# A change to a kernel

A Trainium2 kernel in Tile for eight cores. Each change is traced through the code before it is run; then its result is given, and at the end why.

## The inputs

From the reference program:

~~~python
D_MODEL = 2048
BATCH = 1
SEQ = 256
DEPTH = 1
GRID_W = 64
N_MEM = 256
HEAD_DIM = 128
NA_HEADS = 8
NA_WIN_ROWS = 8
NA_WIN_COLS = 16
SG_GROUPS = 4
SG_CHUNK = 128
MEM_HEADS = 4
D_NA = NA_HEADS * HEAD_DIM
D_SG = SG_GROUPS * HEAD_DIM
D_MEM = MEM_HEADS * HEAD_DIM
D_MIX = D_NA + D_SG + D_MEM
D_IN = 3 * D_NA + 2 * D_SG + D_MEM
D_FF = 5632
EPS = 1e-6
NEG_INF = -1e30
kernel_name = "hybrid_natten_gmlp_memxattn_macaron"
_drawn_inputs = setup_float32
def setup_float32(seed: int = 0) -> dict:
    key = jax.random.key(0)
    ks = jax.random.split(key, 32)
    L = DEPTH
    def nrm(k, shape, scale):
        return jax.random.normal(k, shape, jnp.float32) * scale
    def gain(k, shape):
        return 1.0 + 0.05 * jax.random.normal(k, shape, jnp.float32)
    return {
        "x": nrm(ks[0], (BATCH, SEQ, D_MODEL), 1.0),
        "mem": nrm(ks[1], (BATCH, N_MEM, D_MODEL), 1.0),
        "ffn1_norm_pre": gain(ks[2], (L, D_MODEL)),
        "ffn1_w_gate_up": nrm(ks[3], (L, D_MODEL, 2 * D_FF), D_MODEL ** -0.5),
        "ffn1_w_down": nrm(ks[4], (L, D_FF, D_MODEL), D_FF ** -0.5),
        "ffn1_norm_post": gain(ks[5], (L, D_MODEL)),
        "mix_norm_pre": gain(ks[6], (L, D_MODEL)),
        "mem_norm": gain(ks[7], (L, D_MODEL)),
        "w_in": nrm(ks[8], (L, D_MODEL, D_IN), D_MODEL ** -0.5),
        "w_mem_kv": nrm(ks[9], (L, D_MODEL, 2 * D_MEM), D_MODEL ** -0.5),
        "na_rpb": nrm(ks[10], (L, NA_HEADS, 2 * NA_WIN_ROWS - 1, 2 * NA_WIN_COLS - 1), 0.1),
        "sg_ln_gain": gain(ks[11], (L, SG_GROUPS, HEAD_DIM)),
        "sg_ln_bias": nrm(ks[12], (L, SG_GROUPS, HEAD_DIM), 0.02),
        "sg_w_spatial": nrm(ks[13], (L, SG_GROUPS, SG_CHUNK, SG_CHUNK), SG_CHUNK ** -0.5),
        "sg_b_spatial": nrm(ks[14], (L, SG_GROUPS, SG_CHUNK), 0.02),
        "out_norm_na": gain(ks[15], (L, D_NA)),
        "out_norm_sg": gain(ks[16], (L, D_SG)),
        "out_norm_mem": gain(ks[17], (L, D_MEM)),
        "w_out": nrm(ks[18], (L, D_MIX, D_MODEL), D_MIX ** -0.5),
        "mix_norm_post": gain(ks[19], (L, D_MODEL)),
        "ffn2_norm_pre": gain(ks[20], (L, D_MODEL)),
        "ffn2_w_gate_up": nrm(ks[21], (L, D_MODEL, 2 * D_FF), D_MODEL ** -0.5),
        "ffn2_w_down": nrm(ks[22], (L, D_FF, D_MODEL), D_FF ** -0.5),
        "ffn2_norm_post": gain(ks[23], (L, D_MODEL)),
        "final_norm": gain(ks[24], (L, D_MODEL)),
    }
def setup_float32(seed=0):
    import zlib
    import numpy as np
    out = dict(_drawn_inputs(seed))
    spreads = {}
    factors = {'sg_ln_gain': 3.228,
     'sg_ln_bias': 8.0,
     'sg_b_spatial': 8.0,
     'out_norm_sg': 3.215,
     'out_norm_mem': 3.365,
     'ffn2_norm_post': 3.634}
    for name, (base, spread) in spreads.items():
        noise = np.random.default_rng([zlib.crc32(name.encode()), seed]).standard_normal(out[name].shape)
        drawn = base * np.exp(spread * noise) if base else spread * noise
        out[name] = __import__('jax').numpy.asarray(drawn.astype(out[name].dtype))
    for name, factor in factors.items():
        out[name] = (out[name] * factor).astype(out[name].dtype)
    return out
def setup_inputs():
    return {k: jnp.asarray(v).astype(jnp.bfloat16) for k, v in setup_float32(0).items()}
~~~

## The kernel

This version passes the check below.

~~~python
from concourse import bass, mybir
from concourse.replica_groups import get_cc_xor_peer_info
BF = mybir.dt.bfloat16
F32 = mybir.dt.float32
A = mybir.AluOpType
AF = mybir.ActivationFunctionType
AX = mybir.AxisListType
ALL = [list(range(8))]
D = 2048
KT = 16
EPS = 1e-6
NEG = -1e30
SCALE = 128 ** -0.5
def input_shard_spec():
    return {"w_mem_kv": (None, None, ("core_a", "core_b", "hbm"))}
class K:
    def __init__(self, tc, ins, out):
        self.tc, self.nc, self.ins, self.out = tc, tc.nc, ins, out
    def consts(self):
        nc, cp = self.nc, self.cp
        self.ident = cp.tile([128, 128], BF, name="ident")
        nc.gpsimd.memset(self.ident[:], 0.0)
        nc.gpsimd.affine_select(out=self.ident[:], in_=self.ident[:], compare_op=A.not_equal, fill=1.0,
                                base=0, pattern=[[-1, 128]], channel_multiplier=1)
        self.flip = cp.tile([128, 128], BF, name="flip")
        nc.gpsimd.memset(self.flip[:], 0.0)
        for s in (63, 191):
            nc.gpsimd.affine_select(out=self.flip[:], in_=self.flip[:], compare_op=A.not_equal, fill=1.0,
                                    base=-s, pattern=[[1, 128]], channel_multiplier=1)
        nc.gpsimd.memset(self.flip[0:64, 64:128], 0.0)
        nc.gpsimd.memset(self.flip[64:128, 0:64], 0.0)
        self.bd = cp.tile([128, 16, 8], F32, name="bd")
        nc.gpsimd.memset(self.bd[:], 1.0 / D)
        nc.gpsimd.affine_select(out=self.bd[:], in_=self.bd[:], compare_op=A.is_ge, fill=0.0,
                                base=0, pattern=[[-8, 16], [0, 8]], channel_multiplier=1)
        nc.gpsimd.affine_select(out=self.bd[:], in_=self.bd[:], compare_op=A.is_ge, fill=0.0,
                                base=7, pattern=[[8, 16], [0, 8]], channel_multiplier=-1)
        self.mhalf = cp.tile([128, 16], F32, name="mhalf")
        nc.gpsimd.memset(self.mhalf[:], -0.5)
        self.bd16 = cp.tile([128, 16], F32, name="bd16")
        nc.gpsimd.tensor_scalar(out=self.bd16[:], in0=self.bd[:, :, 0], scalar1=D / 8.0, scalar2=None, op0=A.mult)
        self.ones128 = cp.tile([128, 128], F32, name="ones128")
        nc.gpsimd.memset(self.ones128[:], 1.0)
        self.ones = cp.tile([128, 1], BF, name="ones")
        nc.gpsimd.memset(self.ones[:], 1.0)
    def warm(self, n):
        ps = self.pacc.tile([128, 4, 128], F32, name="acc")
        for _ in range(n):
            self.nc.tensor.matmul(ps[:], self.ident[:], self.ident[:].unsqueeze(1).broadcast_to([128, 4, 128]), start=True, stop=True)
    def load(self, us, out, in_):
        self.loads.append((us, out, in_))
    def pull(self, us, after=None):
        while self.loads and us > 0:
            t, o, i = self.loads.pop(0)
            us -= t
            d = self.nc.sync.dma_start(out=o, in_=i)
            if after is not None:
                self.tc.add_manual_dep(d.ins, after.ins.name, mybir.DependencyInfo(
                    mybir.DependencyClass.Sync, mybir.DependencyReason.DATA), reason="load behind exchange")
                after = None
    def pull_all(self, tile, after=None):
        n = max([i + 1 for i, (_, o, _) in enumerate(self.loads) if o.tensor is tile[:].tensor], default=0)
        self.pull(sum(l[0] for l in self.loads[:n]) - 0.01 if n else 0, after)
    def load_x(self):
        nc, cp, q = self.nc, self.cp, self.nc.sync
        self.rows = cp.tile([16, 128], BF, name="rows")
        self.xin = [self.xp.tile([128, D], BF, name="xin") for _ in range(2)]
        for lo, n in ((0, 512), (512, 512), (1024, 1024)):
            q.dma_start(out=self.xin[0][:, lo:lo + n], in_=self.ins["x"][0, 0:128, lo:lo + n])
            if lo == 0:
                q.dma_start(out=self.rows[0:16, :], in_=self.ins["ffn1_norm_pre"][0].rearrange("(k f) -> k f", f=128))
    def load_x1(self):
        for j in range(2):
            self.nc.sync.dma_start(out=self.xin[1][:, j * 1024:(j + 1) * 1024], in_=self.ins["x"][0, 128:256, j * 1024:(j + 1) * 1024])
    def load_small1(self):
        nc, cp, ins, pid, grp = self.nc, self.cp, self.ins, self.pid, self.grp
        q = nc.sync
        self.rows2 = cp.tile([64, 128], BF, name="rows2")
        nc.gpsimd.memset(self.rows2[:], 0.0)
        self.memr = []
        for hf in range(2):
            t = cp.tile([128, 256], BF, name=f"memr{hf}")
            self.load(0.2, t[:], ins["mem"][0, bass.ds(pid * 16 + hf * 128, 16), :].rearrange("t (c f) -> t c f", f=256))
            self.memr.append(t)
        self.load_gain("mem_norm")
        self.load(0.1, self.rows2[32:33, :], ins["out_norm_na"][0:1, bass.ds(pid * 128, 128)])
        self.load(0.1, self.rows2[33:34, :], ins["out_norm_sg"][0:1, bass.ds(grp * 128, 128)])
        self.load(0.1, self.rows2[34:35, :], ins["out_norm_mem"][0:1, bass.ds(grp * 128, 128)])
        for p, n in ((35, "sg_ln_gain"), (36, "sg_ln_bias")):
            self.load(0.1, self.rows2[p:p + 1, :], ins[n][0, bass.ds(grp, 1), :])
        self.xres = []
        for hf in range(2):
            t = cp.tile([128, 256], BF, name=f"xres{hf}")
            self.load(0.1, t[:], ins["x"][0, bass.ds(pid * 16 + hf * 128, 16), :].rearrange("t (c f) -> t c f", f=256))
            self.xres.append(t)
        self.load_gain("ffn1_norm_post")
        self.load_gain("mix_norm_pre")
    def load_gain(self, n):
        t = self.cp.tile([128, 256], BF, name={"final_norm": "g_mem_norm", "ffn2_norm_pre": "memr0", "ffn2_norm_post": "memr1"}.get(n, "g_" + n))
        a = self.ins[n][0, 0:1]
        self.load(0.2, t[:], bass.AP(a.tensor, 0, [[0, 16], [256, 8], [1, 256]]))
        self.g[n] = t
    def load_small2(self):
        nc, cp, ins, pid, grp = self.nc, self.cp, self.ins, self.pid, self.grp
        self.bsb = cp.tile([128, 128], BF, name="bsb")
        self.wsr = cp.tile([128, 128], BF, name="wsr")
        for t, n in ((self.bsb, "sg_b_spatial"),):
            self.load(0.18, t[:], ins[n][0, bass.ds(grp, 1), :].broadcast_to([128, 128]))
        self.load(0.18, self.wsr[:], ins["sg_w_spatial"][0, bass.ds(grp, 1), :, :].rearrange("o p q -> (o p) q"))
        self.bmr = []
        a = ins["na_rpb"][0, bass.ds(pid, 1), 0:1, 0:1]
        for hf in range(2):
            t = cp.tile([128, 4, 64], BF, name=f"bmr{hf}")
            for rr in range(2):
                r = hf * 2 + rr
                src = bass.AP(a.tensor, a.offset + ((7 - r) * 31 - 48), [[1, 64], [31, 4], [1, 64]])
                self.load(0.18, t[rr * 64:(rr + 1) * 64], src)
            self.bmr.append(t)
    def col_gains(self, rows, name):
        nc = self.nc
        n = rows.shape[0]
        ps = self.ptp.tile([128, n], BF, name="tp")
        nc.tensor.transpose(ps[:], rows[:], self.ident[0:n, 0:n])
        t = self.cp.tile([128, n], F32, name=name)
        nc.vector.tensor_copy(t[:], ps[:])
        return t
    def prep_w(self):
        nc, cp = self.nc, self.cp
        ps = self.ptp.tile([128, 128], BF, name="tp")
        nc.tensor.transpose(ps[:], self.wsr[:], self.ident[:])
        self.wsT = cp.tile([128, 128], BF, name="wsT")
        nc.scalar.copy(self.wsT[:], ps[:])
        yield
        ps = self.ptp.tile([128, 128], F32, name="tp")
        nc.tensor.matmul(ps[:], self.onesb[:], self.wsT[:], start=True, stop=True)
        self.sbias = cp.tile([128, 128], F32, name="sbias")
        nc.vector.scalar_tensor_tensor(out=self.sbias[:], in0=ps[:], scalar=self.gcol2[:, 36:37], in1=self.bsb[:], op0=A.mult, op1=A.add)
        yield
    def col_mask(self):
        nc = self.nc
        self.cm = self.cp.tile([128, 64], BF, name="cm")
        nc.gpsimd.memset(self.cm[:], 0.0)
        for rr in range(2):
            v = self.cm[rr * 64:(rr + 1) * 64]
            nc.gpsimd.affine_select(out=v[:, 16:64], in_=v[:, 16:64], compare_op=A.is_gt, fill=NEG,
                                    base=8 - 16, pattern=[[-1, 48]], channel_multiplier=1)
            nc.gpsimd.affine_select(out=v[:, 0:48], in_=v[:, 0:48], compare_op=A.is_ge, fill=NEG,
                                    base=8, pattern=[[1, 48]], channel_multiplier=-1)
    def rsqrt(self, dst, src, n=1):
        self.nc.gpsimd.tensor_tensor(out=dst, in0=src, in1=self.mhalf[:, 0:n], op=A.pow)
    def transpose_x(self, hf, xT, gcol):
        nc = self.nc
        x = self.xin[hf]
        for k4 in range(4):
            ps = self.pacc.tile([128, 4, 128], BF, name="acc")
            for kk in range(4):
                k = k4 * 4 + kk
                nc.tensor.transpose(ps[:, kk, :], x[:, k * 128:(k + 1) * 128], self.ident[:])
            o = xT[:, k4 * 4:k4 * 4 + 4, hf * 128:(hf + 1) * 128]
            if k4 != 1:
                nc.vector.tensor_tensor(out=o, in0=ps[:], in1=gcol[:, k4 * 4:k4 * 4 + 4].unsqueeze(2).broadcast_to([128, 4, 128]), op=A.mult)
            else:
                for kk in range(4):
                    k = k4 * 4 + kk
                    nc.scalar.activation(o[:, kk, :], ps[:, kk, :], AF.Copy, scale=gcol[:, k:k + 1])
    def tok_r(self, x):
        nc = self.nc
        ss = self.sm.tile([128, 4], F32, name="nss", bufs=2)
        for i in range(2):
            j = self.bp.tile([128, 8, 128], BF, name="part", bufs=3)
            nc.scalar.activation(j[:].rearrange("p a b -> p (a b)"), x[:, i * 1024:(i + 1) * 1024], AF.Square, accum_out=ss[:, i:i + 1])
        nc.vector.tensor_tensor(out=ss[:, 2:3], in0=ss[:, 0:1], in1=ss[:, 1:2], op=A.add)
        nc.vector.tensor_scalar(out=ss[:, 1:2], in0=ss[:, 2:3], scalar1=1.0 / D, scalar2=EPS, op0=A.mult, op1=A.add)
        self.rsqrt(ss[:, 2:3], ss[:, 1:2])
        return ss[:, 2:3]
    def bcast_r(self, r, rbc):
        nc = self.nc
        dg = self.sm.tile([128, 128], F32, name="dg")
        nc.vector.tensor_scalar(out=dg[:], in0=self.ident[:], scalar1=r, scalar2=None, op0=A.mult)
        ps = self.ptp.tile([128, 128], F32, name="tp")
        nc.tensor.matmul(ps[:], self.ones128[:], dg[:], start=True, stop=True)
        nc.vector.tensor_copy(rbc, ps[:])
    def load_gu(self, wgu_d, first):
        nc, pid = self.nc, self.pid
        wgu = self.wp.tile([128, 16, 2, 704], BF, name="wgu")
        if first:
            v = wgu_d[0].rearrange("(k p) (h f) -> p k h f", p=128, h=2)
        else:
            v = wgu_d[0].rearrange("(c p i) (h f) -> p c i h f", p=128, i=2, h=2)
        for k in range(16):
            vk = v[:, k] if first else v[:, k // 2, k % 2]
            self.load(1.04, wgu[:, k], vk[:, :, bass.ds(pid * 704, 704)])
        return wgu
    def load_wd(self, wd_d, wd=None):
        nc, pid = self.nc, self.pid
        if wd is None:
            wd = self.wp.tile([128, 6, 2048], BF, name="wd")
            nc.gpsimd.memset(wd[0:64, 5, :], 0.0)
        for j in range(5):
            self.load(1.59, wd[:, j, :], wd_d[0, bass.ds(pid * 704 + 64 + j * 128, 128), :])
        self.load(0.8, wd[64:128, 5, :], wd_d[0, bass.ds(pid * 704, 64), :])
        return wd
    def gu(self, wgu, xk, rbc, hT, hf):
        nc = self.nc
        bank = [self.pacc.tile([128, 4, 128], F32, name="acc") for _ in range(3)]
        place = [(0, 0), (0, 1), (0, 2), (0, 3), (2, 0), (2, 1), (1, 0), (1, 1), (1, 2), (1, 3), (2, 2)]
        first, last = {0: 0, 1: 6, 2: 4}, {0: 3, 1: 9, 2: 10}
        wf = wgu[:].rearrange("p k h f -> p k (h f)")
        def mm(k, n):
            b, q = place[n]
            nc.tensor.matmul(bank[b][:, q, :], wf[:, k, n * 128:(n + 1) * 128], xk(k),
                             start=(k == 0 and first[b] == n), stop=(k == 15 and last[b] == n))
        for k in range(12):
            for n in range(11):
                mm(k, n)
            yield
        for b in (0, 2, 1):
            for k in range(12, 16):
                for n in range(11):
                    if place[n][0] == b:
                        mm(k, n)
            if b:
                yield
        tok = slice(hf * 128, hf * 128 + 128)
        t = self.sm.tile([128, 6, 128], F32, name="gt")
        t2 = self.sm.tile([128, 5, 128], F32, name="gt2")
        s = self.sm.tile([128, 6, 128], F32, name="gs")
        def scale(o, i, n):
            nc.vector.tensor_tensor(out=o, in0=i, in1=rbc.unsqueeze(1).broadcast_to([128, n, 128]), op=A.mult)
        scale(t[:, 0:4, :], bank[0][:], 4)
        scale(t[:, 4:6, :], bank[2][:, 0:2, :], 2)
        nc.scalar.activation(s[0:64, 0:5, :], t[64:128, 0:5, :], AF.Silu)
        nc.scalar.activation(s[64:128, 0:5, :], t[0:64, 1:6, :], AF.Silu)
        nc.scalar.activation(s[64:128, 5, :], t[0:64, 0, :], AF.Silu)
        scale(t2[:, 0:4, :], bank[1][:], 4)
        scale(t2[:, 4:5, :], bank[2][:, 2:3, :], 1)
        nc.vector.tensor_tensor(out=hT[:, 0:5, tok], in0=s[:, 0:5, :], in1=t2[:], op=A.mult)
        nc.vector.tensor_tensor(out=hT[64:128, 5, tok], in0=s[64:128, 5, :], in1=t[64:128, 5, :], op=A.mult)
    def down(self, wd, hT, hf, sems):
        nc, cc = self.nc, self.cc
        wv = wd[:].rearrange("p j (c i f) -> p j i c f", c=8, i=2)
        recv = self.recv[hf]
        for i in range(2):
            part = self.bp.tile([128, 8, 128], BF, name="part", bufs=3)
            for q, c0, n in ((0, 0, 4), (1, 4, 2), (1, 6, 2)):
                ps = self.pacc.tile([128, n * 128], F32, name="acc")
                for j in range(6):
                    nc.tensor.matmul(ps[:], hT[:, j, hf * 128:(hf + 1) * 128], wv[:, j, i, c0:c0 + n, :], start=(j == 0), stop=(j == 5))
                    if j == 2 and n == 4:
                        yield
                o = part[:, c0:c0 + n, :].rearrange("p c f -> p (c f)")
                if c0 < 6:
                    nc.scalar.copy(o, ps[:])
                else:
                    self.ev = nc.vector.tensor_copy(o, ps[:])
                if c0 == 6:
                    inc = cc.remote_dma_broadcast_einops(recv[:, :, i, :], part[:], remote_sem=sems[i],
                                                         rearrange="R (S p) c f -> S (p c) R f")
                    cc.wait_inc(sems[i], inc, acquire=[recv[:, :, i, :]])
                yield
    def row_r(self, cols, w, ps=None):
        nc = self.nc
        more = ps is not None
        if not more:
            ps = self.ptp.tile([128, 1], F32, name="tp")
        for n, c in enumerate(cols):
            nc.tensor.matmul(ps[:], self.bd[:].rearrange("p a b -> p (a b)"), c, start=(n == 0 and not more), stop=(n == len(cols) - 1))
        t = self.sm.tile([128, 2], F32, name="rr", bufs=4)
        nc.vector.tensor_scalar(out=t[:, 0:1], in0=ps[:], scalar1=w ** -2, scalar2=EPS * w ** -2, op0=A.mult, op1=A.add)
        self.rsqrt(t[:, 1:2], t[:, 0:1])
        return t[:, 1:2]
    def pre_res(self, hres, gnext):
        t = self.cp.tile([128, 256], F32, name="hresg", bufs=2)
        self.nc.gpsimd.tensor_tensor(out=t[:], in0=hres[:], in1=gnext[:], op=A.mult)
        return t
    def mean_parts(self, fg, hres, sl, ss, c):
        nc = self.nc
        j = self.sm.tile([128, 256], F32, name="s", bufs=2)
        nc.vector.tensor_tensor_reduce(out=j[:, sl], in0=fg[:, sl], in1=hres[:, sl], scale=2.0, scalar=0.0,
                                       op0=A.mult, op1=A.add, accum_out=ss[:, c + 1:c + 2])
        j = self.sm.tile([128, 256], BF, name="junkd", bufs=2)
        nc.scalar.activation(j[:, sl], fg[:, sl], AF.Square, accum_out=ss[:, c:c + 1])
    def chain(self, src, gpost, gnext, hres, hresg, w, sems, dst, rdst, keep, final):
        nc, cc = self.nc, self.cc
        ss = self.sm.tile([128, 8], F32, name="css", bufs=2)
        fg = self.sm.tile([128, 256], F32, name="fg", bufs=2)
        fgp = self.sm.tile([128, 256], F32, name="fgp", bufs=2)
        kind, f = src
        junk = self.sm.tile([128, 256], BF, name="junkc", bufs=2)
        bd = self.bd[:].rearrange("p a b -> p (a b)")
        psr = None
        split = final and keep == 1
        for i in range(2 if kind == "sum" else 1):
            if kind == "sum":
                sl = slice(i * 128, i * 128 + 128)
                ps = self.pacc.tile([128, 128], F32, name="acc")
                for r in range(8):
                    nc.tensor.matmul(ps[:], self.ident[:], f[:, r, i, :], start=(r == 0), stop=(r == 7))
                if i:
                    psr = self.ptp.tile([128, 1], F32, name="tp")
                    nc.tensor.matmul(psr[:], bd, ss[:, 0:1], start=True, stop=False)
                fi = ps[:]
            else:
                sl, fi = slice(0, 256), f[:]
            nc.scalar.activation(junk[:, sl], fi, AF.Square, accum_out=ss[:, i:i + 1])
            nc.vector.tensor_tensor(out=fg[:, sl], in0=fi, in1=gpost[:, sl], op=A.mult)
            last = ss[:, i:i + 1]
            if split:
                self.mean_parts(fg, hres, slice(i * 128, i * 128 + 128), ss, 2 + 2 * i)
                if i == 0:
                    nc.vector.tensor_tensor(out=fgp[:, sl], in0=fg[:, sl], in1=gnext[:, sl], op=A.mult)
            yield
        r = self.row_r([last], w, psr)
        if final and not split:
            self.mean_parts(fg, hres, slice(0, 256), ss, 2)
        sl = slice(128 if split else 0, 256)
        nc.vector.tensor_tensor(out=fgp[:, sl], in0=fg[:, sl], in1=gnext[:, sl], op=A.mult)
        if final:
            yield
            ps = self.ptp.tile([128, 2], F32, name="tp")
            for c in (2, 4)[:1 + split]:
                nc.tensor.matmul(ps[:], bd, ss[:, c:c + 2], start=(c == 2), stop=(c == 2 + 2 * split))
            m = self.sm.tile([128, 8], F32, name="mh", bufs=2)
            yield
            nc.vector.scalar_tensor_tensor(out=m[:, 3:4], in0=ps[:, 1:2], scalar=r, in1=self.hsq[:, keep:keep + 1], op0=A.mult, op1=A.add)
            nc.vector.tensor_tensor(out=m[:, 2:3], in0=r, in1=r, op=A.mult)
            nc.vector.scalar_tensor_tensor(out=m[:, 4:5], in0=ps[:, 0:1], scalar=m[:, 2:3], in1=m[:, 3:4], op0=A.mult, op1=A.add)
            nc.vector.tensor_scalar(out=m[:, 5:6], in0=m[:, 4:5], scalar1=0.0, scalar2=EPS, op0=A.max, op1=A.add)
            self.rsqrt(m[:, 6:7], m[:, 5:6])
            hg = self.sm.tile([128, 256], F32, name="s", bufs=2)
            nc.vector.scalar_tensor_tensor(out=hg[:], in0=fgp[:], scalar=r, in1=hresg[:], op0=A.mult, op1=A.add)
            yield
            o = self.bp.tile([128, 256], BF, name="fin", bufs=2)
            nc.vector.tensor_scalar(out=o[:], in0=hg[:], scalar1=m[:, 6:7], scalar2=None, op0=A.mult)
            w = 128 // len(sems)
            for n, sem in enumerate(sems):
                p = slice(w * n, w * n + w)
                inc = cc.remote_dma_broadcast_einops(dst[p], o[p], remote_sem=sem, repeat="R p f -> S p R f")
                cc.wait_inc(sem, inc, acquire=[dst[p]])
            yield
            return
        yield
        h = self.cp.tile([128, 256], F32, name=keep, bufs=2)
        hg = self.sm.tile([128, 256], BF, name="hg", bufs=2)
        nc.vector.scalar_tensor_tensor(out=hg[:], in0=fgp[:], scalar=r, in1=hresg[:], op0=A.mult, op1=A.add)
        junk = self.sm.tile([128, 256], BF, name="junkc", bufs=2)
        yield
        snd = self.bp.tile([128, 16, 8, 2], BF, name="snd", bufs=2)
        self.transpose_send(hg, snd)
        inc = cc.remote_dma_broadcast_einops(dst[:], snd[:].rearrange("p t c i -> p (t c i)"), remote_sem=sems[0],
                                             repeat="R p f -> S p R f")
        cc.wait_inc(sems[0], inc, acquire=[dst[:]])
        yield
        nc.vector.scalar_tensor_tensor(out=h[:], in0=fg[:], scalar=r, in1=hres[:], op0=A.mult, op1=A.add)
        nc.scalar.activation(junk[:], h[:], AF.Square, accum_out=ss[:, 2:3])
        yield
        r2 = self.row_r([ss[:, 2:3]], 1.0)
        m16 = self.sm.tile([128, 16], F32, name="m16", bufs=2)
        nc.vector.tensor_scalar(out=m16[:], in0=self.bd16[:], scalar1=r2, scalar2=None, op0=A.mult)
        yield
        ps = self.ptp.tile([128, 16], F32, name="tp")
        nc.tensor.matmul(ps[:], self.ones128[:], m16[:], start=True, stop=True)
        r16 = self.bp.tile([128, 16], F32, name="r16", bufs=2)
        self.ev = nc.vector.tensor_copy(r16[:], ps[:])
        inc = cc.remote_dma_broadcast_einops(rdst, r16[:], remote_sem=sems[1], repeat="R p f -> S p R f")
        cc.wait_inc(sems[1], inc, acquire=[rdst])
        self.hout = h
        yield
    def load_mixer(self):
        nc, half, grp = self.nc, self.half, self.grp
        w = self.ins["w_in"][0].rearrange("(c p i) f -> p c i f", p=128, i=2)
        self.win = self.wp.tile([128, 3, 8, 256], BF, name="win")
        self.wgrp = self.wp.tile([128, 3, 8, 128], BF, name="wgrp")
        for t, n, offs in ((self.win, 256, (0, 1024, 2048)), (self.wgrp, 128, (3584, 3072, 4096))):
            for s, off in enumerate(offs):
                v = t[:, s].rearrange("p (c i) f -> p i c f", i=2)
                for i in range(2):
                    self.load(0.73, v[:, i], w[:, bass.ds(half * 4, 4), i, bass.ds(grp * n + off, n)])
    def load_wkv(self):
        wk = self.ins["w_mem_kv"][0].rearrange("(c p i) f -> p c (i f)", p=128, i=2)
        self.wkv = self.wp.tile([128, 16, 128], BF, name="wkv")
        for c in range(0, 8, 4):
            self.load(0.75, self.wkv[:, 2 * c:2 * c + 8].rearrange("p (c i) f -> p c (i f)", i=2), wk[:, c:c + 4])
    def load_wout(self):
        nc, pid = self.nc, self.pid
        w = self.ins["w_out"][0].rearrange("(k p) f -> p k f", p=128)
        self.wout = self.wp.tile([128, 16, 256], BF, name="wout")
        for k in range(0, 16, 4):
            self.load(0.79, self.wout[:, k:k + 4], w[:, k:k + 4, bass.ds(pid * 256, 256)])
    def mem_gather(self, hf, sem):
        nc, cc = self.nc, self.cc
        x = self.memr[hf]
        ss = self.sm.tile([128, 1], F32, name="mss", bufs=2)
        junk = self.sm.tile([128, 256], BF, name="junkc", bufs=2)
        nc.scalar.activation(junk[:], x[:], AF.Square, accum_out=ss[:])
        yield
        r = self.row_r([ss[:]], 1.0)
        xn = self.sm.tile([128, 256], BF, name="hg", bufs=2)
        nc.vector.scalar_tensor_tensor(out=xn[:], in0=x[:], scalar=r, in1=self.g["mem_norm"][:], op0=A.mult, op1=A.mult)
        yield
        snd = self.bp.tile([128, 16, 8, 2], BF, name="snd", bufs=2)
        self.transpose_send(xn, snd)
        dst = self.memg[hf]
        inc = cc.remote_dma_broadcast_einops(dst, snd[:].rearrange("p t c i -> p (t c i)"), remote_sem=sem,
                                             repeat="R p f -> S p R f")
        cc.wait_inc(sem, inc, acquire=[dst])
        yield
    def transpose_send(self, hg, snd):
        nc = self.nc
        for i in range(2):
            ps = self.ptp.tile([128, 16, 8], BF, name="tp")
            nc.tensor.transpose(ps[:].rearrange("p t c -> p (t c)"), hg[:].rearrange("p (f i) -> p i f", i=2)[:, i, :], self.ident[:])
            self.evt = (nc.vector.tensor_copy if i and self.split_copy else nc.scalar.copy)(snd[:, :, :, i], ps[:])
    def mem_kv(self, sem):
        nc, cc = self.nc, self.cc
        ps = self.pacc.tile([128, 2, 128], F32, name="acc")
        mk = [m.rearrange("p r (t k) -> p k (r t)", k=16) for m in self.memg]
        for hf in range(2):
            for k in range(16):
                nc.tensor.matmul(ps[:, hf, :], self.wkv[:, k, :], mk[hf][:, k, :], start=(k == 0), stop=(k == 15))
                if k % 8 == 7:
                    yield
        kv = self.bp.tile([128, 256], BF, name="fin", bufs=2)
        self.ev = nc.scalar.copy(kv[:], ps[:].rearrange("p a b -> p (a b)"))
        inc = cc.remote_dma_broadcast_einops(self.kvall[:], kv[:], remote_sem=sem, repeat="R p f -> S p R f")
        cc.wait_inc(sem, inc, acquire=[self.kvall[:]])
        yield
    def mem_v(self):
        nc = self.nc
        self.kmT = self.cp.tile([128, 256], BF, name="kmT")
        vT = self.sm.tile([128, 256], BF, name="vT")
        self.vm = self.cp.tile([128, 2, 128], BF, name="vm")
        nc.scalar.copy(self.kmT[:], self.kvall[:, bass.ds(self.grp, 1), :].rearrange("p o f -> p (o f)"))
        nc.scalar.copy(vT[:], self.kvall[:, bass.ds(self.grp + 4, 1), :].rearrange("p o f -> p (o f)"))
        yield
        ps = self.ptp.tile([128, 2, 128], BF, name="tp")
        for m in range(2):
            nc.tensor.transpose(ps[:, m, :], vT[:, m * 128:(m + 1) * 128], self.ident[:])
        nc.scalar.copy(self.vm[:], ps[:])
        yield
    def to_peer(self, n, dst, src):
        for arm in self.tc.SwitchCoreId([mybir.EngineType.Pool], n=128):
            peer = get_cc_xor_peer_info(arm.logical, 1)
            self.cc.remote_dma(dst, src(1 - arm.logical % 2), remote_sem=self.sem_p[n], pid=peer.peer_pid,
                               routing_id=peer.peer_routing_id, dma_engine_mask=0xFFFF)
        self.cc.wait_inc(self.sem_p[n], 16, acquire=[dst])
    def half_rows(self, hf):
        self.nc.vector.tensor_copy(self.xs[:, hf], self.xn1[:, hf].rearrange("p r (t k) -> p (r t) k", k=16)[:, :, bass.ds(self.half * 8, 8)])
    def factor(self, hf):
        j = self.sm.tile([128, 128], F32, name="dg")
        self.nc.vector.tensor_tensor_reduce(out=j[:], in0=self.rn1[:, hf].rearrange("p r t -> p (r t)"), in1=self.ident[:], scale=1.0,
                                            scalar=0.0, op0=A.mult, op1=A.add, accum_out=self.rc[:, hf:hf + 1])
    def proj_group(self, hf, parts):
        nc, xk = self.nc, self.xs[:, hf].rearrange("p t k -> p k t")
        if 0 in parts:
            self.psg = self.pacc.tile([128, 3, 128], F32, name="acc")
        for s in parts:
            for k in range(8):
                a, b = self.wgrp[:, s, k, :], xk[:, k, :]
                if s == 0:
                    a, b = b, a
                nc.tensor.matmul(self.psg[:, s, :], a, b, start=(k == 0), stop=(k == 7))
    def group_out(self, hf):
        nc, ps, x = self.nc, self.psg, self.gsnd
        rb = self.rn1[:, hf].rearrange("p r t -> p (r t)")
        nc.vector.tensor_scalar(out=x[:, hf, 0, :], in0=ps[:, 0, :], scalar1=self.rc[:, hf:hf + 1], scalar2=None, op0=A.mult)
        nc.vector.tensor_tensor(out=x[:, hf, 1, :], in0=ps[:, 1, :], in1=rb, op=A.mult)
        self.ev = nc.vector.scalar_tensor_tensor(out=x[:, hf, 2, :], in0=ps[:, 2, :], scalar=SCALE, in1=rb, op0=A.mult, op1=A.mult)
    def proj_qk(self, hf, s):
        nc, xk = self.nc, self.xs[:, hf].rearrange("p t k -> p k t")
        ps = self.psqk[hf, s] = self.pacc.tile([128, 2, 128], F32, name="acc")
        for h in range(2):
            for k in range(8):
                nc.tensor.matmul(ps[:, h, :], self.win[:, s, k, h * 128:h * 128 + 128], xk[:, k, :], start=(k == 0), stop=(k == 7))
    def qk_out(self, hf, s):
        rb = self.rn1[:, hf].rearrange("p r t -> p (r t)")
        self.ev = self.nc.vector.scalar_tensor_tensor(out=self.qksnd[:, :, s, hf, :], in0=self.psqk[hf, s][:], scalar=(SCALE, 1.0)[s],
                                                      in1=rb.unsqueeze(1).broadcast_to([128, 2, 128]), op0=A.mult, op1=A.mult)
    def proj_values(self, hf):
        nc, xk = self.nc, self.xs[:, hf].rearrange("p t k -> p k t")
        ps = self.pacc.tile([128, 256], F32, name="acc")
        for k in range(8):
            nc.tensor.matmul(ps[:], xk[:, k, :], self.win[:, 2, k, :], start=(k == 0), stop=(k == 7))
        self.ev = nc.scalar.activation(self.vsnd[:, :, hf, :], ps[:].rearrange("p (h f) -> p h f", h=2), AF.Copy, scale=self.rc[:, hf:hf + 1])
    def sum_qk(self):
        mine = self.qksnd[:, bass.ds(self.half, 1)].rearrange("p o s n t -> p (o s n t)")
        self.nc.vector.tensor_tensor(out=self.qkv[:, 0:2].rearrange("p s n t -> p (s n t)"), in0=mine,
                                     in1=self.qkrecv[:].rearrange("p s n t -> p (s n t)"), op=A.add)
    def sum_values(self):
        mine = self.vsnd[:, bass.ds(self.half, 1)].rearrange("p o n t -> p (o n t)")
        self.nc.vector.tensor_tensor(out=self.vh[:].rearrange("p n t -> p (n t)"), in0=mine, in1=self.vrecv[:].rearrange("p n t -> p (n t)"), op=A.add)
    def sum_group(self):
        nc = self.nc
        self.gs = self.sm.tile([128, 6, 128], F32, name="gs")
        self.uv = self.gs[:, 4:6].rearrange("p a b -> p (a b)")
        self.qm = self.sm.tile([128, 128], BF, name="qm")
        mine = self.gsnd[:, bass.ds(self.half, 1)].rearrange("p o s t -> p (o s) t")
        nc.vector.tensor_tensor(out=self.gs[:, 4:6], in0=mine[:, 0:2], in1=self.grecv[:, 0:2], op=A.add)
        nc.vector.tensor_tensor(out=self.qm[:], in0=mine[:, 2], in1=self.grecv[:, 2], op=A.add)
    def attn(self, slot):
        nc = self.nc
        ps = self.pacc.tile([128, 256], F32, name="acc")
        if slot < 2:
            nc.tensor.matmul(ps[:], self.flip[:], self.bmr[slot][:].rearrange("p a b -> p (a b)"), start=True, stop=False)
            nc.tensor.matmul(ps[:].rearrange("p (a b) -> p a b", b=64), self.ident[:], self.cm[:].unsqueeze(1).broadcast_to([128, 4, 64]),
                             start=False, stop=False)
            yield
            nc.tensor.matmul(ps[:], self.qkv[:, 0, slot, :], self.qkv[:, 1].rearrange("p a b -> p (a b)"), start=False, stop=True)
            v, gcol = self.vh[:], 32
        else:
            nc.tensor.matmul(ps[:], self.qm[:], self.kmT[:], start=True, stop=True)
            v, gcol = self.vm[:], 34
        st = self.sm.tile([128, 4], F32, name="st", bufs=2)
        nc.vector.tensor_reduce(out=st[:, 0:1], in_=ps[:], axis=AX.X, op=A.max, negate=True)
        p = self.sm.tile([128, 256], BF, name="p", bufs=2)
        nc.scalar.activation(p[:], ps[:], AF.Exp, bias=st[:, 0:1], scale=1.0, accum_out=st[:, 1:2])
        yield
        nc.vector.reciprocal(st[:, 2:3], st[:, 1:2])
        pn = self.sm.tile([128, 256], BF, name="pn", bufs=2)
        nc.vector.tensor_scalar(out=pn[:], in0=p[:], scalar1=st[:, 2:3], scalar2=None, op0=A.mult)
        yield
        pst = self.ptp.tile([128, 2, 128], BF, name="tp")
        for m in range(2):
            nc.tensor.transpose(pst[:, m, :], pn[:, m * 128:(m + 1) * 128], self.ident[:])
        pT = self.sm.tile([128, 2, 128], BF, name="pT", bufs=2)
        nc.vector.tensor_copy(pT[:], pst[:])
        yield
        ps = self.pacc.tile([128, 128], F32, name="acc")
        for m in range(2):
            nc.tensor.matmul(ps[:], v[:, m, :], pT[:, m, :], start=(m == 0), stop=(m == 1))
        yield from self.emit_y(ps[:], gcol, slot)
    def emit_y(self, yT, gcol, slot):
        nc, cc = self.nc, self.cc
        if slot == 2:
            self.evy = nc.vector.tensor_scalar(out=self.ysend[:, slot, :], in0=yT, scalar1=self.gcol2[:, gcol:gcol + 1], scalar2=None, op0=A.mult)
        else:
            self.evy = nc.scalar.activation(self.ysend[:, slot, :], yT, AF.Copy, scale=self.gcol2[:, gcol:gcol + 1])
        if slot != 2:
            self.send_y(slot)
        yield
        sq = self.sm.tile([128, 128], BF, name="sq", bufs=4)
        if slot == 2:
            nc.vector.tensor_tensor(out=sq[:], in0=yT, in1=yT, op=A.mult)
        else:
            nc.scalar.activation(sq[:], yT, AF.Square)
        yield
        ps = self.ptp.tile([128, 1], F32, name="tp")
        nc.tensor.matmul(ps[:], sq[:], self.ones[:], start=True, stop=True)
        c = slot
        self.evs = nc.vector.tensor_scalar(out=self.sst[:, c:c + 1], in0=ps[:], scalar1=0.5 if c < 2 else 1.0, scalar2=None, op0=A.mult)
        yield
    def send_y(self, slot):
        cc, sem = self.cc, self.sem_y[slot]
        inc = cc.remote_dma_broadcast_einops(self.yall[:, :, slot, :], self.ysend[:, slot, :], remote_sem=sem,
                                             repeat="R p f -> S p R f")
        cc.wait_inc(sem, inc, acquire=[self.yall[:, :, slot, :]])
    def gelu2(self, o, x, t, eng):
        nc = self.nc
        c0 = (2 / 3.141592653589793) ** 0.5
        a, b, c, th = [t[:, n, :] for n in range(4)]
        nc.scalar.activation(a, x, AF.Square)
        yield
        eng.tensor_scalar(out=b, in0=a, scalar1=c0 * 0.044715, scalar2=c0, op0=A.mult, op1=A.add)
        eng.tensor_tensor(out=c, in0=b, in1=x, op=A.mult)
        nc.scalar.activation(th, c, AF.Tanh)
        yield
        nc.vector.scalar_tensor_tensor(out=o, in0=th, scalar=1.0, in1=x, op0=A.add, op1=A.mult)
    def spatial_v(self):
        nc = self.nc
        y2 = self.gs[:, 2, :]
        yield from self.gelu2(y2, self.uv[:, 0:128], self.sm.tile([128, 6, 128], F32, name="gt"), nc.vector)
        yield
        bs = self.sm.tile([128, 6], F32, name="bs")
        nc.vector.bn_stats(bs[:], y2)
        mv = self.sm.tile([128, 4], F32, name="mv")
        nc.vector.bn_aggr(mv[:, 0:2], bs[:])
        nc.vector.tensor_scalar(out=mv[:, 2:3], in0=mv[:, 1:2], scalar1=4 * EPS, scalar2=None, op0=A.add)
        self.rsqrt(mv[:, 3:4], mv[:, 2:3])
        yield
        self.vn = self.sm.tile([128, 128], BF, name="vn")
        nc.vector.tensor_scalar(out=self.vn[:], in0=y2, scalar1=mv[:, 0:1], scalar2=mv[:, 3:4], op0=A.subtract, op1=A.mult)
        yield
    def spatial_u(self):
        yield from self.gelu2(self.gs[:, 3, :], self.uv[:, 128:256], self.sm.tile([128, 5, 128], F32, name="gt2"), self.nc.gpsimd)
        yield
    def spatial(self):
        nc = self.nc
        psm = self.pacc.tile([128, 128], F32, name="acc")
        nc.tensor.matmul(psm[:], self.vn[:], self.wsT[:], start=True, stop=True)
        mx = self.sm.tile([128, 128], F32, name="v1")
        nc.vector.scalar_tensor_tensor(out=mx[:], in0=psm[:], scalar=self.gcol2[:, 35:36], in1=self.sbias[:], op0=A.mult, op1=A.add)
        yield
        ysg = self.sm.tile([128, 128], F32, name="v2")
        nc.vector.scalar_tensor_tensor(out=ysg[:], in0=mx[:], scalar=0.5, in1=self.gs[:, 3, :], op0=A.mult, op1=A.mult)
        yield from self.emit_y(ysg[:], 33, 2)
    def send_ss(self):
        nc, cc = self.nc, self.cc
        dst = self.ssall
        inc = cc.remote_dma_broadcast_einops(dst[:], self.sst[:], remote_sem=self.sem_ss[0], repeat="R p f -> S p R f")
        cc.wait_inc(self.sem_ss[0], inc, acquire=[dst[:]])
    def branch_r(self):
        nc = self.nc
        t = self.sm.tile([128, 2, 3], F32, name="br0")
        nc.vector.tensor_reduce(out=t[:, :, 0], in_=self.ssall[:, :, 0:2].rearrange("p r s -> p s r"), axis=AX.X, op=A.add)
        nc.vector.tensor_reduce(out=t[:, :, 1:3], in_=self.ssall[:, :, 2:4].rearrange("p (g n) b -> p n b g", n=2), axis=AX.X, op=A.add)
        u = self.sm.tile([128, 2, 3], F32, name="br1")
        nc.vector.tensor_scalar(out=u[:], in0=t[:], scalar1=1.0 / 512, scalar2=EPS, op0=A.mult, op1=A.add)
        r = self.sm.tile([128, 2, 3], F32, name="brr0")
        for hf in range(2):
            self.rsqrt(r[:, hf], u[:, hf], 3)
        return r
    def out_mm(self, hf, slot):
        nc = self.nc
        ps = self.pacc.tile([128, 256], F32, name="acc")
        if slot == 0:
            for h in range(8):
                nc.tensor.matmul(ps[:], self.yall[:, h, hf, :], self.wout[:, h, :], start=(h == 0), stop=(h == 7))
        else:
            for g in range(4):
                nc.tensor.matmul(ps[:], self.yall[:, 2 * g + hf, slot, :], self.wout[:, 4 * slot + g, :], start=(g == 0), stop=(g == 3))
        return ps
    def out_send(self, hf, t1, ps, r, sem):
        nc, cc = self.nc, self.cc
        o = self.bp.tile([128, 256], BF, name="fin", bufs=2)
        self.ev = nc.vector.scalar_tensor_tensor(out=o[:], in0=ps[:], scalar=r, in1=t1[:], op0=A.mult, op1=A.add)
        dst = self.orecv[hf]
        inc = cc.remote_dma_broadcast_einops(dst[:], o[:], remote_sem=sem, rearrange="R (S p) f -> S (p R) f")
        cc.wait_inc(sem, inc, acquire=[dst[:]])
    def store(self, hf, pieces):
        v = self.out[0, hf * 128:hf * 128 + 128, :].rearrange("(r t) (c f) -> (t c) r f", r=8, c=8)
        w = 128 // pieces
        for n in range(pieces):
            p = slice(w * n, w * n + w)
            self.nc.sync.dma_start(out=v[p], in_=self.gat[hf][p])
    def run(self):
        nc, tc, ins, cc = self.nc, self.tc, self.ins, self.cc
        pid = nc.partition_id()
        self.pid = pid
        self.grp = pid // 2
        self.half = pid % 2
        with tc.manual_schedule():
            self.body()
    def body(self):
        nc, tc, ins, cc = self.nc, self.tc, self.ins, self.cc
        s = iter(cc.sems)
        sem_d = [[next(s), next(s)] for _ in range(4)]
        sem_c = [[next(s), next(s)] for _ in range(6)]
        self.sem_y = [next(s) for _ in range(4)]
        self.sem_ss = [next(s) for _ in range(2)]
        sem_o = [next(s), next(s)]
        sem_m = [next(s) for _ in range(3)]
        self.sem_p = [next(s) for _ in range(3)]
        sem_f = [sem_c[4][:1], [*sem_c[5], sem_c[4][1], next(s)]]
        self.loads, self.g = [], {}
        self.split_copy = True
        nc.scalar.preload_act_table_set("silu_and_others")
        self.load_x()
        self.consts()
        wgu1 = self.load_gu(ins["ffn1_w_gate_up"], True)
        big, self.loads = self.loads, []
        self.load_small1()
        small, late, self.loads = self.loads[:-4], self.loads[-4:], []
        for n, l in enumerate(big):
            self.loads.append(l)
            if n >= 2 and small:
                self.loads.append(small.pop(0))
        wd1 = self.load_wd(ins["ffn1_w_down"])
        self.loads += late
        self.load_x1()
        self.pull(99)
        self.warm(3)
        gcol = self.col_gains(self.rows, "gcol")
        xT = self.bp.tile([128, 16, 256], BF, name="xT")
        self.transpose_x(0, xT, gcol)
        rx = self.cp.tile([128, 2, 128], F32, name="rx")
        hT = self.bp.tile([128, 6, 256], BF, name="hT")
        nc.gpsimd.memset(hT[0:64, 5, :], 0.0)
        ga = self.gu(wgu1, lambda k: xT[:, k, 0:128], rx[:, 0], hT, 0)
        gb = self.gu(wgu1, lambda k: xT[:, k, 128:256], rx[:, 1], hT, 1)
        self.col_mask()
        self.onesb = self.cp.tile([128, 128], BF, name="onesb")
        nc.gpsimd.memset(self.onesb[:], 1.0)
        self.transpose_x(1, xT, gcol)
        rr = [self.tok_r(self.xin[hf]) for hf in range(2)]
        mg = [self.mem_gather(hf, sem_m[hf]) for hf in range(2)]
        for k in range(12):
            take(ga, 1)
            take(gb, 1)
            if k in (5, 6):
                self.bcast_r(rr[k - 5], rx[:, k - 5])
            if k in (5, 6, 7, 8):
                take(mg[(k - 5) % 2], 1)
            if k > 9:
                take(mg[k - 10])
        self.load_wkv()
        self.load_mixer()
        big, self.loads = self.loads, []
        self.load_small2()
        for n in ("mix_norm_post", "ffn2_norm_pre"):
            self.load_gain(n)
        small, self.loads = self.loads, []
        for n, l in enumerate(big):
            self.loads.append(l)
            if small:
                self.loads.append(small.pop(0))
        self.load_wout()
        self.pull(1.3, self.evt)
        take(ga)
        take(gb)
        wgu2 = self.load_gu(ins["ffn2_w_gate_up"], False)
        late, self.loads = self.loads[-8:], self.loads[:-8]
        for n in ("ffn2_norm_post", "final_norm"):
            self.load_gain(n)
        self.loads += late
        hres = self.xres
        hresg = [self.pre_res(hres[hf], self.g["mix_norm_pre"]) for hf in range(2)]
        def ch1(hf):
            return self.chain(("sum", self.recv[hf]), self.g["ffn1_norm_post"], self.g["mix_norm_pre"], hres[hf], hresg[hf], 0.5,
                              sem_c[hf], self.xn1[:, hf], self.rn1[:, hf], "h1", False)
        da, db, ca, cb = self.down(wd1, hT, 0, sem_d[0]), self.down(wd1, hT, 1, sem_d[1]), ch1(0), ch1(1)
        self.qkv = self.cp.tile([128, 2, 2, 128], BF, name="qkv")
        self.vh = self.cp.tile([128, 2, 128], BF, name="vh")
        self.ysend = self.bp.tile([128, 4, 128], BF, name="ysend")
        self.sst = self.bp.tile([128, 4], F32, name="sst")
        self.gcol2 = self.col_gains(self.rows2, "gcol2")
        take(da, 2)
        nc.scalar.preload_act_table_set("exp_and_others")
        take(da, 2)
        self.pull(1.9, self.ev)
        take(da)
        self.pull(1.9, self.ev)
        take(db, 4)
        self.pull_all(self.wsr)
        pw = self.prep_w()
        take(pw, 1)
        self.pull(2.6, self.ev)
        take(ca, 2)
        take(db, 2)
        take(ca, 1)
        take(db, 1)
        take(ca, 1)
        take(pw)
        take(db)
        take(ca, 2)
        self.pull(2.0, self.evt)
        mk = self.mem_kv(sem_m[2])
        self.xs = self.xp.tile([128, D], BF, name="xin")[:].rearrange("p (h t k) -> p h t k", h=2, k=8)
        self.qksnd = self.bp.tile([128, 2, 2, 2, 128], BF, name="qksnd")
        self.vsnd = self.bp.tile([128, 2, 2, 128], BF, name="vsnd")
        self.psqk = {}
        self.gsnd = self.bp.tile([128, 2, 3, 128], BF, name="gsnd")
        na0, na1, mm, sv, sp = self.attn(0), self.attn(1), self.attn(3), self.spatial_v(), self.spatial()
        self.rc = self.sm.tile([128, 2], F32, name="rc2")
        take(cb, 1)
        take(mk, 2)
        take(ca, 1)
        take(cb, 1)
        take(mk, 1)
        take(cb, 1)
        take(ca)
        h1a = self.hout
        self.half_rows(0)
        take(mk, 1)
        take(cb, 1)
        self.proj_group(0, (0,))
        take(cb, 2)
        self.proj_group(0, (1, 2))
        take(mk)
        take(cb, 1)
        self.proj_qk(0, 0)
        self.half_rows(1)
        take(cb)
        h1b = self.hout
        hs = [h1a, h1b]
        self.pull(1.5, self.ev)
        self.factor(0)
        self.group_out(0)
        self.proj_group(1, (0, 1, 2))
        mv = self.mem_v()
        take(mv, 1)
        self.qk_out(0, 0)
        self.proj_qk(0, 1)
        self.factor(1)
        self.group_out(1)
        self.to_peer(0, self.grecv[:], lambda o: self.gsnd[:, o])
        self.pull_all(self.wout, self.ev)
        self.proj_qk(1, 0)
        self.qk_out(0, 1)
        take(mv)
        self.sum_group()
        take(sv, 1)
        take(mm, 1)
        self.proj_qk(1, 1)
        self.qk_out(1, 0)
        take(sv, 1)
        take(na0, 1)
        take(na1, 1)
        self.qk_out(1, 1)
        self.to_peer(1, self.qkrecv[:], lambda o: self.qksnd[:, o])
        su = self.spatial_u()
        take(su, 2)
        self.pull(1.0, self.ev)
        take(mm, 1)
        self.proj_values(0)
        take(sv, 2)
        self.sum_qk()
        take(mm, 1)
        take(sv)
        self.proj_values(1)
        self.to_peer(2, self.vrecv[:], lambda o: self.vsnd[:, o])
        hresg = [self.pre_res(hs[hf], self.g["ffn2_norm_pre"]) for hf in range(2)]
        take(mm, 1)
        take(na0, 1)
        take(na1, 1)
        take(mm, 1)
        take(su)
        take(sp, 1)
        self.warm(2)
        take(na0, 1)
        take(na1, 1)
        self.sum_values()
        self.warm(2)
        take(na0, 1)
        take(na1, 1)
        take(na0, 1)
        take(na1, 1)
        take(sp, 2)
        self.load_wd(ins["ffn2_w_down"], wd1)
        ps3 = [self.out_mm(hf, 3) for hf in range(2)]
        take(mm)
        take(na0, 1)
        take(na1, 1)
        take(sp)
        take(na0)
        take(na1)
        self.send_ss()
        self.send_y(2)
        self.pull(1.9, self.evs)
        ps0 = [self.out_mm(hf, 0) for hf in range(2)]
        br = self.branch_r()
        for hf in range(2):
            ps2 = self.out_mm(hf, 2)
            t0 = self.sm.tile([128, 256], F32, name="s", bufs=2)
            nc.scalar.activation(t0[:], ps0[hf][:], AF.Copy, scale=br[:, hf, 0:1])
            t = self.sm.tile([128, 256], F32, name="fg", bufs=2)
            nc.vector.scalar_tensor_tensor(out=t[:], in0=ps3[hf][:], scalar=br[:, hf, 2:3], in1=t0[:], op0=A.mult, op1=A.add)
            self.out_send(hf, t, ps2, br[:, hf, 1:2], sem_o[hf])
            self.pull(0.9, self.ev)
        self.warm(3)
        def ch2(hf):
            return self.chain(("sb", self.orecv[hf]), self.g["mix_norm_post"], self.g["ffn2_norm_pre"], hs[hf], hresg[hf], 1.0,
                              sem_c[2 + hf], self.xn2[hf], self.rn2[:, hf], "h2", False)
        ca, cb = ch2(0), ch2(1)
        xk = [x[:].rearrange("p r (t k) -> p k (r t)", k=16) for x in self.xn2]
        ga, gb = [self.gu(wgu2, lambda k, hf=hf: xk[hf][:, k, :], self.rn2[:, hf].rearrange("p r t -> p (r t)"), hT, hf) for hf in range(2)]
        self.split_copy = False
        take(ca, 2)
        self.warm(5)
        take(ca, 1)
        take(cb, 1)
        take(ca, 1)
        self.warm(2)
        take(cb, 1)
        take(cb, 2)
        take(ca, 1)
        take(cb, 1)
        nc.scalar.preload_act_table_set("silu_and_others")
        self.warm(1)
        self.pull(2.2, self.evt)
        take(ga, 2)
        take(ca, 1)
        take(cb, 1)
        take(ga, 2)
        take(ca)
        h2a = self.hout
        take(cb)
        h2 = [h2a, self.hout]
        self.pull(99, self.ev)
        take(ga, 1)
        hresg = [self.pre_res(h2[hf], self.g["final_norm"]) for hf in range(2)]
        q = self.sm.tile([128, 2], F32, name="hsq1")
        for hf in range(2):
            junk = self.sm.tile([128, 256], BF, name="junkc", bufs=2)
            nc.scalar.activation(junk[:], h2[hf][:], AF.Square, accum_out=q[:, hf:hf + 1])
        for k in range(12):
            take(gb, 1)
            if k < 7:
                take(ga, 1)
            if k == 4:
                ps = self.ptp.tile([128, 2], F32, name="tp")
                nc.tensor.matmul(ps[:], self.bd[:].rearrange("p a b -> p (a b)"), q[:], start=True, stop=True)
                self.hsq = self.sm.tile([128, 2], F32, name="hsq2")
                nc.vector.tensor_copy(self.hsq[:], ps[:])
        take(ga)
        take(gb)
        def ch3(hf):
            return self.chain(("sum", self.recv[hf]), self.g["ffn2_norm_post"], self.g["final_norm"], h2[hf], hresg[hf], 0.5,
                              sem_f[hf], self.gat[hf], None, hf, True)
        take(self.down(wd1, hT, 0, sem_d[2]))
        db, ca, cb = self.down(wd1, hT, 1, sem_d[3]), ch3(0), ch3(1)
        take(db, 2)
        take(ca, 1)
        take(db, 1)
        take(ca, 1)
        take(db, 1)
        take(ca, 1)
        take(db, 2)
        take(ca, 2)
        take(db)
        take(ca)
        self.store(0, 1)
        take(cb, 1)
        take(cb)
        self.store(1, 4)
def take(gen, n=10 ** 9):
    for _ in range(n):
        if next(gen, gen) is gen:
            return
def kernel(tc, ins, outs):
    k = K(tc, ins, outs[0])
    with tc.sbuf_pool(name="cp", bufs=1) as k.cp, tc.sbuf_pool(name="wp", bufs=1) as k.wp, \
            tc.sbuf_pool(name="xp", bufs=2) as k.xp, tc.sbuf_pool(name="bp", bufs=1) as k.bp, \
            tc.sbuf_pool(name="sm", bufs=1) as k.sm, tc.sbuf_pool(name="rp", bufs=1) as rp, \
            tc.psum_pool(name="pacc", bufs=6) as k.pacc, tc.psum_pool(name="ptp", bufs=2) as k.ptp:
        k.recv = [rp.tile([128, 8, 2, 128], BF, name=f"recv{i}") for i in range(2)]
        k.xn1 = rp.tile([128, 2, 8, 256], BF, name="xn1")
        k.xn2 = [k.xn1[:, 0], k.xn1[:, 1]]
        k.rn1 = rp.tile([128, 2, 8, 16], F32, name="rn1")
        k.rn2 = rp.tile([128, 2, 8, 16], F32, name="rn2")
        k.yall = rp.tile([128, 8, 4, 128], BF, name="yall")
        k.ssall = rp.tile([128, 8, 4], F32, name="ssall")
        k.orecv = [rp.tile([128, 256], BF, name=f"orecv{i}") for i in range(2)]
        k.kvall = rp.tile([128, 8, 256], BF, name="kvall")
        yf = k.yall[:].rearrange("p r s f -> p (r s f)")
        k.gat = [yf[:, i * 2048:(i + 1) * 2048].rearrange("p (r f) -> p r f", r=8) for i in range(2)]
        k.memg = k.gat
        k.qkrecv = rp.tile([128, 2, 2, 128], BF, name="qkrecv")
        k.vrecv = rp.tile([128, 2, 128], BF, name="vrecv")
        k.grecv = rp.tile([128, 3, 128], BF, name="grecv")
        outs_ = [t[:] for t in (*k.recv, k.xn1, k.rn1, k.rn2, k.yall, k.kvall, k.ssall, *k.orecv, k.qkrecv, k.vrecv, k.grecv)]
        with tc.collective(replica_groups=ALL, shared_outs=outs_, sems=36) as k.cc:
            k.run()
~~~

## The check

Each version is built for the chip and then run in the instruction-level simulator with its race detector on. The run must end, and the outputs must be finite and agree with the reference within bounds. A version can fail by a data race, a semaphore race, a deadlock, NaN or inf, wrong values, a read of memory that it has not written, or a refusal by the build. The simulator fills memory that was never written with NaN and refuses most reads of bytes that still belong to an earlier tile. Tile gives a tile its slot at its first write; tiles of one tag take their slots in the order in which the code first writes them, while other ready work may be reordered; a deadlock over slots is found when the kernel is built. The race detector takes semaphore waits and drains, with what follows from them, as order. Queue order serves between TensorE's matmuls and transposes, except in the row-tile case below; on another engine it does not order a compute instruction's write after an earlier compute instruction's read, whatever the distance. It also counts as data races, when nothing orders them, two engines on one PSUM bank and 32-partition quadrant, reads included; two matmuls from different row tiles of one tiling mode into one bank and quadrant; and two Pool instructions in which different Q7 cores both read or both write the same 16 partitions, the cores being counted from each operand's start partition. A wait on an engine's compute instruction covers its earlier compute instructions. Most reads of SBUF or PSUM bytes last written under another tensor's name are refused, padding included.

## Change 1, to the kernel above

~~~diff
--- before.py
+++ after.py
@@ -733,7 +733,7 @@
         self.pull_all(self.wsr)
         pw = self.prep_w()
         take(pw, 1)
-        self.pull(2.6, self.ev)
+        self.pull(2.5, self.ev)
         take(ca, 2)
         take(db, 2)
         take(ca, 1)
@@ -742,7 +742,7 @@
         take(pw)
         take(db)
         take(ca, 2)
-        self.pull(2.0, self.evt)
+        self.pull(2.3, self.evt)
         mk = self.mem_kv(sem_m[2])
         self.xs = self.xp.tile([128, D], BF, name="xin")[:].rearrange("p (h t k) -> p h t k", h=2, k=8)
         self.qksnd = self.bp.tile([128, 2, 2, 2, 128], BF, name="qksnd")
~~~

### Trace

1. The diff, hunk by hunk.
- Hunk 1: `self.pull(2.6, self.ev)` becomes `self.pull(2.5, self.ev)`. It touches the budget popped from `self.loads` after `take(pw, 1)`.
- Hunk 2: `self.pull(2.0, self.evt)` becomes `self.pull(2.3, self.evt)`. It touches the same queue before `mem_kv`. No tile, tag, shape, bank or semaphore changes; only which `nc.sync.dma_start` is traced where.

2. The rule: `while self.loads and us > 0` pops one load and does `us -= t`. A load is popped whenever the remaining budget is positive, even when its cost is larger.

3. The queue after `self.pull(99)` empties it. `big` is `load_wkv` (2 × 0.75) and `load_mixer` (2 tiles × 3 offsets × 2 = 12 × 0.73: win0..5, wgrp0..5), 14 loads. `small` is bsb, wsr and four bmr loads (0.18 each), then mix_norm_post and ffn2_norm_pre (0.2 each), 8 loads. Interleaved:
1 wkv0, 2 bsb, 3 wkv1, 4 wsr, 5 win0, 6 bmr0a, 7 win1, 8 bmr0b, 9 win2, 10 bmr1a, 11 win3, 12 bmr1b, 13 win4, 14 mix_norm_post, 15 win5, 16 ffn2_norm_pre, 17–22 wgrp0..5, 23–26 wout (0.79 each).

4. `self.pull(1.3, self.evt)`: 1.3 → 0.55 → 0.37 → −0.38, items 1–3. `load_gu` then appends 16 × 1.04, and two gains are inserted before the last 8. The head is unaffected.

5. First `self.pull(1.9, self.ev)`: wsr 1.72, win0 0.99, bmr0a 0.81, win1 0.08, bmr0b −0.10. Items 4–8.
Second `pull(1.9)`: win2 1.17, bmr1a 0.99, win3 0.26, bmr1b 0.08, win4 −0.65. Items 9–13.
`self.pull_all(self.wsr)`: wsr has left the queue, so n = 0 and the budget is 0. The head is item 14.

6. Hunk 1, old budget 2.6: item 14 2.40, item 15 1.67, item 16 1.47, item 17 0.74, item 18 0.01, item 19 −0.72. Items 14–19.
New budget 2.5: 2.30, 1.57, 1.37, 0.64, −0.09. Items 14–18; item 19 (wgrp2) stays queued. The margins 0.01 and 0.09 are far above rounding.

7. Hunk 2, old budget 2.0 from item 20: 1.27, 0.54, −0.19. Items 20–22.
New budget 2.3 from item 19: 1.57, 0.84, 0.11, −0.62. Items 19–22. Both versions leave item 23 (wout0) at the head, so `self.pull(1.5, self.ev)`, `self.pull_all(self.wout, self.ev)` and every later pull pop the same loads as before. One load moves: wgrp2, which is s = 1, i = 0, source columns `grp * 128 + 3072`, destination `wgrp[:, 1]` at even k.

8. Is wgrp read before its load is traced? Between the two pulls run `ca` (chain on `recv[0]`, gains, `xres`), `db` (`wd1`, `hT`) and `pw` (`onesb`, `wsT`, `gcol2`, `bsb`). None names `self.wgrp`. The first reader is `self.proj_group(0, (0,))`, and slice 1 is first read in `self.proj_group(0, (1, 2))`. Both come after `self.pull(2.3, self.evt)`, by which point items 17–22 are all traced; Tile places the read-after-write waits.

9. Does item 16 move? `ffn2_norm_pre` reuses tag `memr0` with one slot, first written by this load. It is still the third pop of hunk 1's pull, after `take(mg[(k - 5) % 2], 1)` finished reading the earlier `memr0`. Item 14 still carries that pull's manual dependency on `self.ev`. The first write of `wgrp`, item 17, also stays put, so slot assignment is as before.

10. Can the manual dependency deadlock? `add_manual_dep` goes on the first popped load only (`after = None`). In hunk 2 that is now wgrp2 instead of wgrp3. It waits on `self.evt`, the i = 1 copy `nc.vector.tensor_copy` into `snd` in `transpose_send`. Counting `ca`: 2 steps for the two sum trips, 1 to the yield after `fgp`, 1 after `hg`, then `take(ca, 2)` runs `transpose_send` and the `h` update. So `evt` is chain 0's copy, already traced. Its inputs are `hg`, `fgp`, `r`, `hresg` and `recv[0]`. These rest on `wd1`, `xres` and the gains `ffn1_norm_post` and `mix_norm_pre`, all popped by `self.pull(99)`. Nothing upstream of `evt` needs wgrp, so no cycle forms.

11. Does wgrp3 lose protection by losing the dependency? It writes `wgrp[:, 1]` at odd k, in a tile with its own tag in `wp` and no earlier tenant or reader. Its bytes are disjoint from wgrp2's even-k rows of 256 B, so completion order between the two DMAs is irrelevant.

12. Weighing: no instruction is added or removed, and the popped set realigns at item 23. The riskiest access is the delayed write of `wgrp[:, 1]` against its read in `self.proj_group(0, (1, 2))`, closed by `self.pull(2.3, self.evt)` popping items 19–22 first. The version should pass.

Verdict before the run: it passes the check (chance of passing: 96 in 100).

### Result

The version passed the check.

## Why change 1 passed

A near version read memory that it had not written, or went out of bounds:

~~~text
concourse.bass_interp.WorkerFailure: Worker process crashed during simulation: 1 (exit code 1), 2 (exit code 1), 3 (exit code 1), 4 (exit code 1), 5 (exit code 1), 6 (exit code 1), 7 (exit code 1), 8 (exit code 1)
Worker 1 raised RuntimeError: Attempt to read data for sbuf tensor wgrp_644 (id: 65) accessed memory that's uninitialized
(The other workers' errors are in this exception's `raised`, and on stderr.)
~~~

From that version to this one:

~~~diff
--- before.py
+++ after.py
@@ -743,5 +743,5 @@
         take(db)
         take(ca, 2)
-        self.pull(2.0, self.evt)
+        self.pull(2.3, self.evt)
         mk = self.mem_kv(sem_m[2])
         self.xs = self.xp.tile([128, D], BF, name="xin")[:].rearrange("p (h t k) -> p h t k", h=2, k=8)
~~~

The risk is the running budget of `pull`, which fixes where each queued load is traced. Lowering 2.6 to 2.5 ends that pull at −0.09 after two of the six `wgrp` loads instead of three, so four remain. `self.pull(2.3, self.evt)` runs 1.57, 0.84, 0.11, −0.62 and pops all four before `self.proj_group(0, (0,))`.

The near version keeps `self.pull(2.0, self.evt)`: 1.27, 0.54, −0.19, three pops. The last `wgrp` load (s = 2, i = 1, offset 4096, the odd k rows) stays queued until `self.pull(1.5, self.ev)`, which stands after `self.proj_group(0, (1, 2))`. The matmul reading `self.wgrp[:, s, k, :]` at s = 2, k = 1 then has no earlier writer, which fits the message: `wgrp_644` "accessed memory that's uninitialized". The message names no instruction, but `proj_group` is the only reader of `wgrp`, and that matmul is its first read of rows not yet loaded.

The rule comes from the code: `while self.loads and us > 0` pops while any budget remains, and a load orders a reader only when it is traced before that reader. In the kernel before the change, 2.0 was enough because 2.6 left 0.01 after two `wgrp` loads and so popped a third. On a chip the near version would likely read stale SBUF bytes (not run).

The trace in hindsight. Steps 6 to 8 decided it: the recount showed that 2.5 leaves one more `wgrp` load queued, that 2.3 pops items 19–22, and that all six are traced before the first `proj_group`. The near run confirms that the margin of step 7 was the real risk, although the item exposed there is the last load (slice 2, odd k), while step 12 named the delayed `wgrp[:, 1]` write. The pass settles the deadlock question of step 10 for the build and the simulator.

To carry over. When a budget in a chain of `pull` calls is lowered, replay the queue pop by pop through the following pulls and check that every load of a tile is popped before the first traced read of that slice.
